# A change to a kernel

A Trainium2 kernel in raw Bass. Each change is traced through the code before it is run; then its result is given, and at the end why.

## The inputs

From the reference program:

~~~python
D_MODEL = 1024
BATCH = 1
SEQ = 256
DEPTH = 2
N_A_LAYERS = DEPTH // 2
N_B_LAYERS = DEPTH - N_A_LAYERS
N_DENSE = (DEPTH + 1) // 2
N_MOE = DEPTH // 2
HGRN_HEADS = 8
HGRN_HEAD_DIM = D_MODEL // HGRN_HEADS
HGRN_CHUNK = 64
NSA_HEADS = 16
NSA_KV_HEADS = 4
NSA_HPG = NSA_HEADS // NSA_KV_HEADS
NSA_HEAD_DIM = D_MODEL // NSA_HEADS
N_BRANCH = 3
CMP_BLOCK = 32
CMP_STRIDE = 16
CMP_HIDDEN = 256
SLC_BLOCK = 64
SLC_TOP = 16
WINDOW = 512
Q_BLOCK = 128
REL_BUCKETS = 32
REL_MAX_DIST = 2048
FFN_DIM = 2816
N_EXPERTS = 8
TOP_K = 2
EXPERT_DIM = 3584
NORM_EPS = 1e-6
NEG_INF = -1e30
FORCE_BONUS = 1e4
kernel_name = "hybrid_hgrn2_nsa_yoco_moe"
_drawn_inputs = setup_inputs
def setup_inputs(seed: int = 0) -> dict:
    key = jax.random.key(seed)
    ks = jax.random.split(key, 32)
    f32 = jnp.float32
    H, dh, G = NSA_HEADS, NSA_HEAD_DIM, NSA_KV_HEADS
    def nrm(k, shape, fan_in):
        return jax.random.normal(k, shape, f32) * fan_in ** -0.5
    def gain(k, shape):
        return 1.0 + 0.02 * jax.random.normal(k, shape, f32)
    return {
        'x': jax.random.normal(ks[0], (BATCH, SEQ, D_MODEL), f32),
        'norm_mix_g': gain(ks[1], (DEPTH, D_MODEL)),
        'norm_ffn_g': gain(ks[2], (DEPTH, D_MODEL)),
        'a_w_in': nrm(ks[3], (N_A_LAYERS, D_MODEL, 4 * D_MODEL), D_MODEL),
        'a_w_out': nrm(ks[4], (N_A_LAYERS, D_MODEL, D_MODEL), D_MODEL),
        'a_onorm_g': gain(ks[5], (N_A_LAYERS, HGRN_HEAD_DIM)),
        'lb_param': 0.1 * jax.random.normal(ks[6], (DEPTH, D_MODEL), f32),
        'kv_norm_g': gain(ks[7], (D_MODEL,)),
        'w_kv': nrm(ks[8], (D_MODEL, N_BRANCH * 2 * G * dh), D_MODEL),
        'k_norm_g': gain(ks[9], (N_BRANCH, dh)),
        'cmp_pos_k': 0.02 * jax.random.normal(ks[10], (CMP_BLOCK, dh), f32),
        'cmp_w1_k': nrm(ks[11], (CMP_BLOCK * dh, CMP_HIDDEN), CMP_BLOCK * dh),
        'cmp_w2_k': nrm(ks[12], (CMP_HIDDEN, dh), CMP_HIDDEN),
        'cmp_pos_v': 0.02 * jax.random.normal(ks[13], (CMP_BLOCK, dh), f32),
        'cmp_w1_v': nrm(ks[14], (CMP_BLOCK * dh, CMP_HIDDEN), CMP_BLOCK * dh),
        'cmp_w2_v': nrm(ks[15], (CMP_HIDDEN, dh), CMP_HIDDEN),
        'b_w_in': nrm(ks[16], (N_B_LAYERS, D_MODEL, H * dh + N_BRANCH * H), D_MODEL),
        'b_w_out': nrm(ks[17], (N_B_LAYERS, H * dh, D_MODEL), H * dh),
        'b_qnorm_g': gain(ks[18], (N_B_LAYERS, dh)),
        'rel_bias': 0.2 * jax.random.normal(ks[19], (REL_BUCKETS, H), f32),
        'ffn_w_gu': nrm(ks[20], (N_DENSE, D_MODEL, 2 * FFN_DIM), D_MODEL),
        'ffn_w_down': nrm(ks[21], (N_DENSE, FFN_DIM, D_MODEL), FFN_DIM),
        'moe_router': nrm(ks[22], (N_MOE, D_MODEL, N_EXPERTS), D_MODEL),
        'moe_w_gu': nrm(ks[23], (N_MOE, N_EXPERTS, D_MODEL, 2 * EXPERT_DIM), D_MODEL),
        'moe_w_down': nrm(ks[24], (N_MOE, N_EXPERTS, EXPERT_DIM, D_MODEL), EXPERT_DIM),
    }
def setup_inputs(seed=0):
    import zlib
    import numpy as np
    out = dict(_drawn_inputs(seed))
    spreads = {}
    factors = {'kv_norm_g': 5.87,
     'k_norm_g': 4.062,
     'cmp_pos_k': 22.76,
     'cmp_pos_v': 35.645,
     'b_qnorm_g': 3.703}
    for name, (base, spread) in spreads.items():
        noise = np.random.default_rng([zlib.crc32(name.encode()), seed]).standard_normal(out[name].shape)
        drawn = base * np.exp(spread * noise) if base else spread * noise
        out[name] = __import__('jax').numpy.asarray(drawn.astype(out[name].dtype))
    for name, factor in factors.items():
        out[name] = (out[name] * factor).astype(out[name].dtype)
    return out
~~~

## The kernel

This version passes the check below. Parts that the changes do not touch are left out, as marked.

~~~python
import math
from contextlib import ExitStack
import numpy as np
import concourse.bass as bass
from concourse import mybir
F32 = mybir.dt.float32
F32R = mybir.dt.float32r
I32 = mybir.dt.int32
U32 = mybir.dt.uint32
ALU = mybir.AluOpType
ACT = mybir.ActivationFunctionType
AX = mybir.AxisListType
P = 128
D = 1024
KC = D // P
T = 256
TT = T // P
BANKS = 8
RING, SLOT = 6, 2048
PAIRS = 3
HEADS_A = 8
CH = 32
NCH = T // CH
PER_TILE = NCH // TT
MID = CH // 2 - 1
FFN = 2816
FK = FFN // P
HB, G, HP, DH = 16, 4, 4, 64
ORDER = tuple(reversed(range(TT)))
CMP, STRIDE, HID = 32, 16, 256
NCMP = T // STRIDE - 1
ROWS_C = HB // 2 * NCMP
BUCKETS, MAXDIST = 32, 2048
# ... lines 34 to 40 stand in the diff
TURNS = -(-T // TILE)
ITEMS = 16
assert E + 2 * T // TILE < ITEMS and TURNS == 3
GROUPS = TILE // 32
WIDE = 1792
TILES = ED // WIDE
QUARTER = WIDE // 4
ROWS_DN = WIDE // P
# ... lines 49 to 55 stand in the diff
ITEM += tile_chunks("up", 1) + tile_chunks("dn", 0, range(KC // 2, KC)) + tile_chunks("dn", 1)
PER_ITEM = len(ITEM)
LAG = 4
KEPT = 6
PARTS, HI_AT, LO_AT = 4, 8, 16
assert PER_ITEM % DEEP == 0
# ... lines 62 to 69 left out
def constants():
# ... lines 71 to 83 left out
    c["own"] = p[:, None] // NCMP == np.arange(HB // 2)[None, :]
    c["seen"] = (p[:, None] + P * np.arange(TT)[None, :]) >= CMP - 1
    return {k: v.astype(np.float32) for k, v in c.items()}
def layout(c):
    at, out = 0, {}
    for k, v in c.items():
        out[k] = (at, v.shape[1])
        at += v.shape[1]
    return out, at
# ... lines 93 to 97 left out
    return win
ROW_MIX, ROW_FFN, ROW_KV, ROW_LB = 0, 2 * KC, 4 * KC, 5 * KC
ROW_O, ROW_Q, ROW_K, ROW_POS = 7 * KC, 7 * KC + 1, 7 * KC + 2, 7 * KC + 5
# ... lines 101 to 106 stand in the diff
        if bank is None:
            bank = among[turn[0] % len(among)]
            turn[0] += 1
        jobs[name] = (bank, used[bank])
        used[bank] += 1
# ... lines 112 to 124 left out
        for tt in range(TT):
# ... lines 126 to 131 left out
    for tt in range(TT):
# ... lines 133 to 149 left out
    for br in (1, 2):
# ... lines 151 to 157 left out
        job(("qsum", b))
    job(("hid",), 2)
    job(("hidT",), 3)
# ... lines 161 to 171 stand in the diff
        job(("OT", n), 5 + n % 2)
    turn[0] = 0
    for b in range(4):
# ... lines 175 to 193 left out
def stream_table():
# ... lines 195 to 204 left out
    raw, pair, slots, pairs = {}, {}, [0] * RING, [0] * PAIRS
    for n, name in enumerate(names):
        raw[name] = (n % RING, slots[n % RING])
        slots[n % RING] += 1
        if name[0] != "w1":
            m = sum(pairs) % PAIRS
# ... lines 211 to 213 left out
def trunk(nc, ins, out):
    J, JBASE, JTURN, JPER = job_table()
    HALVES, RAW, RAW_BASE, PAIR, PAIR_BASE = stream_table()
    CPOS, CWIDTH = layout(constants())
    ctx = ExitStack()
    with ctx:
        def sb(name, shape, dt=F32):
# ... lines 221 to 223 left out
        ring = sb("ring", [P, RING, SLOT])
        with nc.sbuf_tensor("more", [P, 2 * PAIRS, SLOT], F32) as more:
            pass
        w_hi = sb("w_hi", [P, PAIRS, SLOT], F32R)
        w_lo = sb("w_lo", [P, PAIRS, SLOT], F32R)
        with nc.sbuf_tensor("between", [P, 2, KC * T], F32) as between:
# ... lines 230 to 232 left out
        with nc.sbuf_tensor("silu_g", [P, KC, T], F32) as silu_g:
# ... lines 234 to 236 left out
        xn = sb("xn", [P, KC, T])
# ... lines 238 to 247 left out
        with nc.sbuf_tensor("o_hi", [P, KC * T], F32R) as o_hi:
            with nc.sbuf_tensor("o_gap", [P, KC * T], F32):
                with nc.sbuf_tensor("o_lo", [P, KC * T], F32R) as o_lo:
                    pass
        arena = sb("arena", [P, AR])
        ps = ctx.enter_context(nc.psum_tensor("ps", [P, BANKS, 512], F32))
# ... lines 254 to 256 left out
        def K(name):
            at, n = CPOS[name]
            return const[:, at:at + n]
        def area(at, *shape, parts=P):
            n = int(np.prod(shape))
            assert at + n <= AR, (at, n)
            v = arena[0:parts, at:at + n]
            if len(shape) == 1:
                return v
            letters = "abcd"[:len(shape)]
            return v.rearrange(f"p ({' '.join(letters)}) -> p {' '.join(letters)}",
                               **{x: s for x, s in zip(letters[1:], shape[1:])})
        x_in = area(0, TT, D)
        rows = area(2048, P)
        x_sq = area(2176, D)
        x_unit = area(3200, TT, D)
# ... lines 273 to 277 left out
        VA = area(12288, TT, D)
        GA = silu_g[:, :, :].rearrange("p (a k) t -> p a (k t)", a=TT)
# ... lines 280 to 288 left out
        def state(g, a):
            if STATE_AT[g, a] is None:
                return xn[:, 2 * g - 2:2 * g, :].rearrange("p a t -> p (a t)").rearrange("p (h e) -> p h e", e=P)
# ... lines 292 to 296 left out
        biasrow = area(6400, 2 * T, parts=HB)
        OT = xn
        QT = area(0, KC, T)
# ... lines 300 to 305 left out
        BD = area(9088, HB, T)
        VB = area(13664, 2, TT, G * DH)
        GH, GHV = area(14688, 2, G * NCMP), area(13184, 2, HB * NCMP)
        KCT = area(14928, G * NCMP)
        KCZ = area(14988, G, 2, NCMP)
        VCZ = between[0:ROWS_C, 0, KC * T - HB // 2 * P:KC * T].rearrange("p (j n) -> p j n", j=HB // 2)
        gates = area(15244, TT, 3 * HB)
        GB = xn[:, KC - 1, :]
        BOTH = 64 + G * NCMP
        qsq = silu_g
        ksq = [silu_g[:, 4 + 2 * br:6 + 2 * br, :] for br in range(2)]
        kcsq = area(8192, G * NCMP)
        LB = area(4096, KEPT, 2, T)
        PTB = between[:, 1, :].rearrange("p (u n) -> p u n", u=4)
        PC = area(8512, TT, HB, NCMP)
        PCS = area(7168, 3, TT * HB)
        RM = area(7296, TT * HB, 2)
        RS = area(7360, TT * HB, 2)
        RW = area(7424, TT * HB, 2)
        PCT = area(7488, TT, 2, P, parts=ROWS_C)
        acc = area(2048, TT, D)
        x_rows, item_x = area(0, TT, D), area(8000, GROUPS, PIECE)
        squares = area(4096, 4, 512)
        tok_ssq, tok_rstd, tok_part = area(11122, 2, TT), area(11126, TT), area(11128, TT)
        XT = area(8768, GROUPS, KC, 32)
        SU = area(4096, GROUPS, QUARTER)
        HT = [between[:, j, 0:GROUPS * QUARTER].rearrange("p (a b t) -> p a b t", a=GROUPS, t=32) for j in range(TILES)]
# ... lines 333 to 339 stand in the diff
        row_f = area(7488, TT, 2)
        row_at = area(7492, TT, 2).bitcast(U32)
        third_row, row_turn = area(7512, E), area(7520, TT, E)
        row_gap, row_later = area(7504, TT, 1), area(7506, TT, 1)
# ... lines 344 to 358 left out
        bank_free = [sem(f"bank_free{b}") for b in range(BANKS)]
        slot_ready = [sem(f"slot_ready{s}") for s in range(RING)]
# ... lines 361 to 366 left out
        hi_ready = [sem(f"hi_ready{m}") for m in range(PAIRS)]
        lo_ready = [sem(f"lo_ready{m}") for m in range(PAIRS)]
        half_used, w1_used = sem("half_used"), sem("w1_used")
        x_hi_ready, x_lo_ready, hid_hi, hid_lo = sem("x_hi_ready"), sem("x_lo_ready"), sem("hid_hi"), sem("hid_lo")
# ... lines 371 to 385 left out
        gelu_ready, sq_b, rs_b, norm_b, gates_ready = [sem(n) for n in ("gelu_ready", "sq_b", "rs_b", "norm_b", "gates_ready")]
        pc_shift, pc_exp, pc_ready = sem("pc_shift"), sem("pc_exp"), sem("pc_ready")
        row_max, exp_done, weight_ready, p_ready, pv_done = [sem(n) for n in ("row_max", "exp_done", "weight_ready", "p_ready", "pv_done")]
# ... lines 389 to 394 left out
        more_ready = [sem(f"more_ready{s}") for s in range(DEEP - RING)]
        chunk_used, hidden_turned, x_turned = sem("chunk_used"), sem("hidden_turned"), sem("x_turned")
        stored = sem("stored")
        def free_bank(eng, job):
            b, k = J[job]
            if k:
                eng.wait_ge(bank_free[b], k)
            return b
        def filled(eng, job):
            b, k = J[job]
            eng.wait_ge(bank_full[b], k + 1)
            return b
        def evacuated(eng, job):
            b, k = J[job]
            eng.wait_ge(bank_free[b], k + 1)
        def halves_used(eng, name):
            if name[0] == "dn" and name[1] < FFN // 256 - 1:
                eng.wait_ge(half_used, name[1] + 1)
            elif name[0] == "dn":
# ... lines 414 to 421 left out
        SPLIT = [n for n in HALVES if n in PAIR]
        PAIR_USER = {m: [n for n in SPLIT if PAIR[n][0] == m] for m in range(PAIRS)}
# ... lines 424 to 449 left out
        def refill(make, eng, name):
            n = SPLIT.index(name) + PAIRS
# ... lines 452 to 455 left out
        FIRST_FREE = sorted(range(PAIRS), key=lambda m: SPLIT.index(PAIR_USER[m][-1]))
        def users_done(eng, m):
            halves_used(eng, PAIR_USER[m][-1])
# ... lines 459 to 461 left out
            return w_hi[:, m, :], w_lo[:, m, :]
        def chunk_slot(m):
            s = m % DEEP
# ... lines 465 to 471 stand in the diff
            return v
        CHUNK_AT = {name: m for m, name in enumerate(ITEM)}
        FILLS = {m: (kind, j, GROUPS - 1) for m, (kind, j, q) in enumerate(ITEM) if kind != "dn" and q == KC - 1}
        FILLS[PER_ITEM - 1] = ("y", 1)
        ALONE = [m for m in range(PER_ITEM) if m not in FILLS]
        def item_chunk_used(eng, m, i):
# ... lines 478 to 480 left out
            else:
                eng.wait_ge(chunk_used, ALONE.index(m) + 1 + i * len(ALONE))
        def kept(eng, i):
            eng.wait_ge(rows_free, i + 1)
# ... lines 485 to 491 stand in the diff
                filled(eng, ("OT", u // 8))
            else:
                eng.wait_ge(pv_done, u - u // 8 + 1)
        block = ctx.enter_context(nc.Block())
        @block.sync
        def _(sp):
            for tt in range(TT):
                sp.dma_start(x_in[:, tt, :], ins["x"][0, P * tt:P * tt + P, :]).then_inc(x_loaded[tt], 16)
# ... lines 500 to 505 left out
            def slot_read(old):
                if old in PAIR:
                    sp.wait_ge(lo_ready[PAIR[old][0]], PAIR[old][1] + 1)
                elif old[1] % 2 == 0:
                    sp.wait_ge(w1_used, 1)
                else:
                    filled(sp, ("hid",))
            def small_loads():
                def row_load(at, src):
                    sp.dma_start(rows[at:at + src.shape[0], 0:src.shape[1]], src).then_inc(rows_loaded, 16)
                sp.dma_start(const[:, 2 * P:CWIDTH], ins["tables"][:, 2 * P:CWIDTH]).then_inc(const_loaded, 16)
# ... lines 517 to 520 left out
                for half in range(2):
                    for at, src in ((ROW_Q, ins["b_qnorm_g"]), (ROW_K, ins["k_norm_g"])):
                        n = src.shape[0]
                        sp.dma_start(rows[at:at + n, DH * half:DH * half + DH], src).then_inc(rows_loaded, 16)
                row_load(ROW_POS, ins["cmp_pos_k"].rearrange("(a b) d -> a (b d)", b=2))
                row_load(ROW_POS + CMP // 2, ins["cmp_pos_v"].rearrange("(a b) d -> a (b d)", b=2))
                sp.dma_start(w_router[:, :, :], ins["moe_router"][0].rearrange("(k p) e -> p k e", p=P)).then_inc(small_loaded, 16)
                sp.dma_start(w_gate[:, :, :], ins["b_w_in"][0].rearrange("(k p) n -> p k n", p=P)[:, :, D:D + 3 * HB]).then_inc(small_loaded, 16)
                for s, n in enumerate(("cmp_w2_k", "cmp_w2_v")):
                    for twice in range(2):
                        sp.dma_start(w2[:, s, :, twice, :], ins[n].rearrange("(k p) d -> p k d", p=P)).then_inc(small_loaded, 16)
                sp.dma_start(tb[0:BUCKETS, :], ins["rel_bias"]).then_inc(small_loaded, 16)
                sp.dma_start(x_gain[:, :], ins["norm_ffn_g"][1].rearrange("(p k) -> p k", k=KC)).then_inc(small_loaded, 16)
            for n, name in enumerate(HALVES):
                s, _k = RAW[name]
                if n == PAIRS:
                    small_loads()
                if n >= RING:
                    old = HALVES[n - RING]
# ... lines 540 to 543 left out
                if kind in which:
                    sp.dma_start(by_cols, columns(w_in, which[kind] * D + 256 * c, 256)).then_inc(slot_ready[s], 16)
                elif kind == "mixA":
                    sp.dma_start(by_cols, columns(w_out_a, 256 * c, 256)).then_inc(slot_ready[s], 16)
                elif kind in ("ga", "up"):
                    at = (FFN if kind == "up" else 0) + 256 * c
                    sp.dma_start(by_cols, columns(gu, at, 256)).then_inc(slot_ready[s], 16)
                elif kind == "dn":
                    sp.dma_start(by_rows, down[256 * c:256 * c + 256, :].rearrange("(k p) n -> p k n", p=P)).then_inc(slot_ready[s], 16)
                elif kind in ("kv0", "k", "v"):
                    at = 512 * c + (256 if kind == "v" else 0) if kind != "kv0" else 256 * c
                    sp.dma_start(by_cols, columns(kv, at, 256)).then_inc(slot_ready[s], 16)
                elif kind == "qB":
                    sp.dma_start(by_cols, columns(w_b, 256 * c, 256)).then_inc(slot_ready[s], 16)
                elif kind == "w1":
                    w1 = ins["cmp_w1_k" if c < 2 else "cmp_w1_v"].rearrange("(a k p) n -> a p k n", a=2, p=P)
                    sp.dma_start(by_cols, w1[c % 2]).then_inc(slot_ready[s], 16)
                else:
                    sp.dma_start(by_cols, columns(w_out_b, 256 * c, 256)).then_inc(slot_ready[s], 16)
            evacuated(sp, ("down", 3))
            for n in range(E + 2 * T // TILE):
                sp.dma_start(item_rows.ap()[n], hT[0:TILE, 0:KC // 2, :].rearrange("p c t -> p (c t)")).then_inc(rows_set, 16)
            e_gu, e_down = ins["moe_w_gu"][0], ins["moe_w_down"][0]
            def load_item(i, e, slot_free):
                w_gu = e_gu[bass.ds(e, 1)].rearrange("o (p k) n -> p (o k) n", p=P)
                w_dn = e_down[bass.ds(e, 1)].rearrange("o (j p r) d -> p (o j) (r d)", j=TILES, p=P)
                for m, (kind, j, q) in enumerate(ITEM):
                    v, ready, _before = chunk_slot(m)
                    slot_free(m, i)
                    if kind == "dn":
                        sp.dma_start(v, w_dn[:, j, WIDE * q:WIDE * q + WIDE]).then_inc(ready, 16)
                    else:
                        at = (ED if kind == "up" else 0) + WIDE * j
                        sp.dma_start(v, w_gu[:, q, at:at + WIDE]).then_inc(ready, 16)
            def after_dense(m, i):
# ... lines 579 to 586 stand in the diff
                n, i = (m - DEEP, i) if m >= DEEP else (m - DEEP + PER_ITEM, i - 1)
                item_chunk_used(sp, n, i)
            load_item(0, 0, after_dense)
            with sp.Fori(1, E) as i:
                load_item(i, i, after_item)
            sp.wait_ge(routed, 1)
            n_items = sp.value_load(route[0:1, ITEMS:ITEMS + 1], min_val=E, max_val=ITEMS - 1)
            with sp.If(n_items > E):
                with sp.Fori(E, n_items) as i:
                    e = sp.value_load(route[0:1, bass.ds(i, 1)], min_val=0, max_val=E - 1)
                    load_item(i, e, after_item)
            for tt in range(TT):
                sp.wait_ge(combined, tt + 1)
                sp.dma_start(out[0, P * tt:P * tt + P, :], acc[:, tt, :]).then_inc(stored, 16)
            sp.wait_ge(stored, 16 * TT)
        @block.gpsimd
        def _(pool):
# ... lines 604 to 619 left out
            def add_squares(s):
                pool.wait_ge(squared, 4 * s)
                pool.tensor_tensor(xn[:, 0:4, :], xn[:, 0:4, :], xn[:, 4:8, :], ALU.add).then_inc(pool_added, 1)
                pool.wait_ge(pool_added, s)
                pool.tensor_tensor(xn[:, 0:2, :], xn[:, 0:2, :], xn[:, 2:4, :], ALU.add).then_inc(squares_added, 1)
# ... lines 625 to 633 left out
            pool.tensor_tensor(w_gate[:, :, :], w_gate[:, :, :], mix_gain.unsqueeze(2).to_broadcast([P, KC, 3 * HB]), ALU.mult).then_inc(gate_folded, 1)
# ... lines 635 to 637 left out
            pool.dma_start(scratch.ap().rearrange("p h x -> h p x"),
                           biasrow[:, 0:row].unsqueeze(1).to_broadcast([HB, COPIES, row])).then_inc(rows_out, 16)
            add_squares(2)
            pool.wait_ge(rows_out, 16)
            for p in range(0, P, COPIES):
                pool.dma_start(BD[p:p + COPIES, :, :], bass.AP(scratch, P - 1 - p, [[HB * row - 1, COPIES], [row, HB], [1, T]])).then_inc(bias_in, 16)
# ... lines 644 to 656 left out
            def by_parity(keys, half, br, r):
                return keys[half, br, :, :].rearrange("p (j r) t -> p r j t", r=2)[:, r, :, :]
            for br in range(2):
                pool.wait_ge(keys_scaled, br + 1)
# ... lines 661 to 667 stand in the diff
            steps = [0]
            def link(ins_):
                steps[0] += 1
                ins_.then_inc(pool_step, 1)
                pool.wait_ge(pool_step, steps[0])
# ... lines 673 to 767 left out
        def _(act):
            steps = [0]
            def link(ins_):
                steps[0] += 1
                ins_.then_inc(act_step, 1)
                act.wait_ge(act_step, steps[0])
# ... lines 774 to 784 left out
            def square_all():
                for b in range(4):
                    act.activation(xn[:, 2 * b:2 * b + 2, :], hT[:, 2 * b:2 * b + 2, :], ACT.Square).then_inc(squared, 1)
            def token_factors(s):
# ... lines 789 to 791 left out
                act.activation(rstd[:, :], ps[:, b, 0:T], ACT.Ln, bias=eps[:, :], scale=1.0 / D).then_inc(bank_free[b], 1)
# ... lines 793 to 936 left out
            for b in range(4):
# ... lines 938 to 940 left out
                act.activation(qsq[:, 2 * b:2 * b + 2, :], QT[:, 2 * b:2 * b + 2, :], ACT.Square).then_inc(query_squared, 1)
# ... lines 942 to 970 left out
            for s in range(len(units) + LAG):
                if s < len(units):
                    w = P * (units[s][0] + 1)
                    for br in range(2):
# ... lines 975 to 979 left out
                        act.activation(v, v, ACT.Exp, bias=RM[:, s, br:br + 1], scale=-1.0, accum_out=RS[:, s, br:br + 1]).then_inc(exp_done, 1)
# ... lines 981 to 987 left out
                if s in CMP_AT:
                    tt = CMP_AT.index(s)
                    act.wait_ge(pc_shift, ORDER.index(tt) + 1)
# ... lines 991 to 1024 left out
            for tt in range(TT):
                act.activation(tok_rstd[:, tt:tt + 1], tok_ssq[:, 1, tt:tt + 1], ACT.Ln, bias=tok_part[:, tt:tt + 1], scale=1.0 / D).then_inc(act_step, 1)
# ... lines 1027 to 1060 left out
        def _(dve):
            steps = [0]
            def link(ins_):
                steps[0] += 1
                ins_.then_inc(dve_step, 1)
                dve.wait_ge(dve_step, steps[0])
# ... lines 1067 to 1079 left out
            for c in range(KC):
# ... lines 1081 to 1084 left out
                if c % 2 == 1:
                    last.then_inc(x_lo_ready, 1)
            def x_lo_of(v):
                x_pieces[0] += 1
                dve.wait_ge(x_hi_ready, x_pieces[0])
                dve.tensor_tensor(x_lo[:, v[0]], v[1], x_hi[:, v[0]].bitcast(F32), ALU.subtract).then_inc(x_lo_ready, 1)
# ... lines 1091 to 1094 left out
            def scaled_lo(gain):
                for b in range(4):
# ... lines 1097 to 1101 left out
                    last.then_inc(x_lo_ready, 1)
# ... lines 1103 to 1139 left out
            def states(tt, a):
                dve.wait_ge(dec_ready, a + 1)
                for c in range(PER_TILE):
# ... lines 1143 to 1147 left out
                    for n in range(4):
                        at = (4 * a + n) * NCH + g
# ... lines 1150 to 1152 left out
            def gated_heads(b):
                a = b // 2
                evacuated(dve, ("g", b))
                for tt in range(TT):
                    k = filled(dve, ("O", tt, a))
                    for h in (2 * b, 2 * b + 1):
                        at = HEADS_A * tt + h
# ... lines 1160 to 1165 left out
            def heads_lo(b):
                x_pieces[0] += 1
                dve.wait_ge(x_hi_ready, x_pieces[0])
                dve.scalar_tensor_tensor(o_lo[:, 512 * b:512 * b + 512], ps[:, 6 + b % 2, :], cols[:, ROW_O:ROW_O + 1],
                                         o_hi[:, 512 * b:512 * b + 512].bitcast(F32), ALU.mult, ALU.subtract).then_inc(x_lo_ready, 1)
# ... lines 1171 to 1201 left out
            def residual(name):
                for b in range(4):
# ... lines 1204 to 1208 left out
                    if name == "mixB" and b == 2:
                        dve.wait_ge(tok_squared, 2)
                        dve.tensor_scalar(tok_part, tok_ssq[:, 0, :], 1.0 / D, EPS, ALU.mult, ALU.add).then_inc(tok_part_ready, 1)
# ... lines 1212 to 1237 left out
            dve.tensor_copy(biasrow, ps[0:HB, k, :]).then_inc(bank_free[k], 1)
# ... lines 1239 to 1247 left out
            for br in (1, 2):
# ... lines 1249 to 1257 left out
                for par in range(2):
                    half = slice(DH * par, DH * par + DH)
                    last = dve.scalar_tensor_tensor(KT[half, br - 1, :, :].rearrange("p (j r) t -> p r j t", r=2)[:, par],
                                                    key_scaled[half, br - 1, :, :], cols[half, ROW_K + br:ROW_K + br + 1],
                                                    ksq[br - 1][half], ALU.mult, ALU.mult)
                last.then_inc(keys_scaled, 1)
            def query_scaled(b):
                k = filled(dve, ("qB", b))
                dve.tensor_tensor(QT[:, 2 * b:2 * b + 2, :], by_token(k), per_token, ALU.mult).then_inc(bank_free[k], 1)
            query_scaled(0)
            refill(make_lo, dve, ("qB", 0))
            for s in range(2):
                dve.wait_ge(shifted, 16 * 8)
                for g in range(G):
                    src = X2[:, s, g, :]
                    src = bass.AP(src.tensor, src.offset, [src.ap[0], [2, CMP // 2], [STRIDE, NCMP]])
                    at = ROW_POS + s * CMP // 2
                    dve.tensor_tensor(RC[:, s, :, NCMP * g:NCMP * g + NCMP], src,
                                      cols[:, at:at + CMP // 2].unsqueeze(2).to_broadcast([P, CMP // 2, NCMP]),
# ... lines 1277 to 1280 left out
            link(dve.tensor_scalar(gates, gates, 1.0, None, ALU.add))
            link(dve.reciprocal(gates, gates))
            link(dve.tensor_scalar(cols[:, ROW_Q:ROW_Q + 1], cols[:, ROW_Q:ROW_Q + 1], DH ** -0.5, None, ALU.mult))
            for b in range(4):
# ... lines 1285 to 1287 left out
                dve.scalar_tensor_tensor(QT[:, v, :], QT[:, v, :], cols[:, ROW_Q:ROW_Q + 1], qsq[:, v, :], ALU.mult, ALU.mult).then_inc(norm_b, 1)
            def biased(s):
                tt, h = units[s]
                w = P * (tt + 1)
                k = filled(dve, ("L", s))
# ... lines 1293 to 1299 stand in the diff
                    else:
                        last.then_inc(bank_free[k], 1)
            dve.wait_ge(bias_in, 16 * P // COPIES)
            for n in range(3):
# ... lines 1304 to 1306 left out
            def cmp_scores(tt):
                pc = PC[:, tt, :, :]
                mx = PCS[:, 0, HB * tt:HB * tt + HB]
# ... lines 1310 to 1313 left out
                k = filled(dve, ("LC", tt))
                dve.tensor_tensor(pc[:, :, 0:reach], ps[:, k, 0:HB * NCMP].rearrange("p (h m) -> p h m", m=NCMP)[:, :, 0:reach],
                                  bass.AP(BD.tensor, BD.offset + ends, [BD.ap[0], [T, HB], [STRIDE, reach]]),
                                  ALU.add).then_inc(bank_free[k], 1)
                evacuated(dve, ("LC", tt))
                link(dve.reduce_max(mx, pc, AX.X))
                dve.tensor_sub(pc, pc, mx.unsqueeze(2).to_broadcast([P, HB, NCMP])).then_inc(pc_shift, 1)
            def cmp_weights(tt):
                pc = PC[:, tt, :, :]
                sm, wt = PCS[:, 1, HB * tt:HB * tt + HB], PCS[:, 2, HB * tt:HB * tt + HB]
                dve.wait_ge(pc_exp, ORDER.index(tt) + 1)
                link(dve.reduce_sum(sm, pc, AX.X))
                link(dve.reciprocal(wt, sm))
# ... lines 1327 to 1333 stand in the diff
                    dve.tensor_copy(PCT[:, tt, :, :], ps[0:ROWS_C, k, 0:T].rearrange("p (a t) -> p a t", a=2)).then_inc(bank_free[k], 1)
                if s == 1:
                    dve.wait_ge(rs_b, 7)
                    evacuated(dve, ("kc",))
                    dve.wait_ge(keys_zero, 1)
                    for par in range(2):
                        half = slice(DH * par, DH * par + DH)
                        last = dve.scalar_tensor_tensor(KCZ[half, :, par, :], KCT[half].rearrange("p (g n) -> p g n", g=G), cols[half, ROW_K:ROW_K + 1],
                                                        kcsq[half].rearrange("p (g n) -> p g n", g=G), ALU.mult, ALU.mult)
                    last.then_inc(norm_b, 1)
                if s == 4:
                    k = filled(dve, ("vc",))
                    wide = [ROWS_C, HB // 2, DH]
# ... lines 1347 to 1352 left out
                    lo_part(dve, ("mixB", 2), s - LO_AT)
                if 2 < s < len(units):
                    biased(s)
                if s in CMP_AT:
# ... lines 1357 to 1372 stand in the diff
            residual("mixB")
            k = filled(dve, ("logits",))
            dve.tensor_copy(lg, ps[:, k, 0:TT * E].rearrange("p (a e) -> p a e", a=TT)).then_inc(bank_free[k], 1)
            evacuated(dve, ("logits",))
# ... lines 1377 to 1386 left out
            dve.tensor_copy(acc[:, 0, 512:D], ps[:, HTOK[1], :]).then_inc(bank_free[HTOK[1]], 1)
# ... lines 1388 to 1407 left out
            dve.reciprocal(tw[:, :, 1:2], tw[:, :, 1:2]).then_inc(top_sig, 1)
# ... lines 1409 to 1446 left out
        def _(pe):
            ident, ones, halves = K("ident"), K("ones"), K("halves")
            def mm(o, w, x, start, stop, **kw):
                return pe.matmul(o, w, x, start=start, stop=stop, **kw)
# ... lines 1451 to 1493 left out
            def project(name, wait_x):
# ... lines 1495 to 1497 left out
                def sweep(weights, part, first, final):
                    for m in range(2):
                        for c in range(KC):
                            if wait_x and m == 0 and c % 2 == 0 and weights is w_hi:
                                pe.wait_ge(x_lo_ready if part else x_hi_ready, x_pieces[0] + c // 2 + 1)
# ... lines 1503 to 1555 left out
            def chunk_scores():
# ... lines 1557 to 1560 left out
                for tt in range(TT):
                    for h in range(HEADS_A):
                        at = CH * (HEADS_A * tt + h)
# ... lines 1564 to 1586 left out
            def heads_turned(b):
                if b >= 2:
                    pe.wait_ge(x_lo_ready, 4 + b - 1)
# ... lines 1590 to 1628 left out
            def down(j):
                pair = pair_ready(pe, ("dn", j))
                pe.wait_ge(hid_lo, j + 1)
                for k in range(2):
                    first, final = j == 0 and k == 0, j == FFN // 256 - 1 and k == 1
                    h = [hid[:, j % 2, part, T * k:T * k + T] for part in range(2)]
                    for m in range(KC):
                        b = J[("down", m // 2)][0]
                        w = [v[:, D * k + P * m:D * k + P * m + P] for v in pair]
# ... lines 1638 to 1642 left out
            for j in range(FFN // 256 + 1):
# ... lines 1644 to 1648 left out
                if j == 1:
                    for n in range(4):
                        free_bank(pe, ("down", n))
# ... lines 1652 to 1654 left out
            b = free_bank(pe, ("biasw",))
            mm(ps[0:HB, b, :], tb[:, :], OH[:, 0:2 * T], True, True).then_inc(bank_full[b], 1)
# ... lines 1657 to 1659 left out
            for br in (1, 2):
# ... lines 1661 to 1663 left out
                b = free_bank(pe, ("ksum", br))
                mm(ps[:, b, :], halves, ksq[br - 1], True, True).then_inc(bank_full[b], 1)
            pe.wait_ge(gate_folded, 1)
            b = free_bank(pe, ("gate",))
# ... lines 1668 to 1672 left out
            for n in range(4):
                pe.wait_ge(query_squared, n + 1)
                b = free_bank(pe, ("qsum", n))
                mm(ps[:, b, :], halves, qsq[:, 2 * n:2 * n + 2, :], True, True).then_inc(bank_full[b], 1)
            def cmp_scores(tt, piece):
                pe.wait_ge(norm_b, 5)
                b = J[("LC", tt)][0] if piece else free_bank(pe, ("LC", tt))
                for j in range(HB // 4 * piece, HB // 4 * piece + HB // 4):
                    last = mm(ps[:, b, 2 * NCMP * j:2 * NCMP * j + 2 * NCMP], QT[:, j, P * tt:P * tt + P],
                              KCZ[:, 2 * j // HP, :, :], True, True)
                if piece:
                    last.then_inc(bank_full[b], 1)
            def scores(u):
                tt, h = units[u]
# ... lines 1687 to 1696 stand in the diff
                b = free_bank(pe, ("PCT", tt))
                for a in range(2):
                    last = pe.transpose(ps[0:ROWS_C, b, P * a:P * a + P], PC[:, tt, 8 * a:8 * a + 8, :].rearrange("p h n -> p (h n)"), ident)
                last.then_inc(bank_full[b], 1)
            def turned(u):
                tt = units[u][0]
                pe.wait_ge(p_ready, u + 1)
                pe.wait_ge(p2_ready, u + 1)
                b = free_bank(pe, ("PT", u)) if turned_with(u) == u else J[("PT", turned_with(u))][0]
                for br in range(2):
                    for s in range(tt + 1):
                        at = P * ((tt + 1) * br + s) + T * (u - turned_with(u))
                        last = pe.transpose(ps[:, b, at:at + P], LB[:, u % KEPT, br, P * s:P * s + P], ident)
                if tt or u % 2 == 1:
                    last.then_inc(bank_full[b], 1)
            def values(u):
                tt, h = units[u]
                g = h // HP
                b = J[("OT", u // 8)][0]
                if u % 8 == 0:
                    free_bank(pe, ("OT", u // 8))
                evacuated(pe, ("PCT", tt))
                evacuated(pe, ("vc",))
                out_at = P * (h // 2 % 4)
                mm(ps[:, b, out_at:out_at + P], VCZ[:, h // 2, :], PCT[:, tt, h // 8, :], True, False, skip_group_check=True)
                for n in range(2):
                    evacuated(pe, ("PT", turned_with(u + n)))
                for br in range(2):
                    for s in range(tt + 1):
                        at = P * ((tt + 1) * br + s)
                        final = br == 1 and s == tt
                        for n in range(2):
                            last = mm(ps[DH * n:DH * n + DH, b, out_at:out_at + P], VB[:, br, s, DH * g:DH * g + DH],
                                      PTB[:, (u + n) % 4, at:at + P], False, final, skip_group_check=True)
# ... lines 1731 to 1733 left out
            b = free_bank(pe, ("hid",))
            for half in range(2):
                w = [raw_arrived(pe, ("w1", 2 * s + half)).rearrange("p (k n) -> p k n", n=HID) for s in range(2)]
                for k in range(CMP // 4):
                    for s in range(2):
                        last = mm(ps[64 * s:64 * s + G * NCMP, b, 0:HID], RC[:, s, CMP // 4 * half + k, :], w[s][:, k, :],
                                  half == 0 and k == 0, half == 1 and k == CMP // 4 - 1, skip_group_check=True)
                last.then_inc(w1_used if half == 0 else bank_full[b], 1)
# ... lines 1742 to 1744 left out
            b = free_bank(pe, ("hidT",))
# ... lines 1746 to 1749 left out
            b = free_bank(pe, ("kc",))
            for m in range(2):
                last = mm(ps[:, b, 0:G * NCMP], w2[:, 0, m, :, :].rearrange("p a d -> p (a d)"), GH[:, m, :], m == 0, m == 1)
            last.then_inc(bank_full[b], 1)
            evacuated(pe, ("hidT",))
            b = free_bank(pe, ("vc",))
            for a in range(2):
                for m in range(2):
                    last = mm(ps[0:ROWS_C, b, DH * a:DH * a + DH], GHV[:, m, ROWS_C * a:ROWS_C * a + ROWS_C], w2[:, 1, m, 0, :], m == 0, m == 1)
# ... lines 1759 to 1761 left out
            mm(ps[:, b, 0:G * NCMP], halves, kcsq, True, True).then_inc(bank_full[b], 1)
# ... lines 1763 to 1800 left out
            logits(range(KC // 2, KC)).then_inc(bank_full[J[("logits",)][0]], 1)
# ... lines 1802 to 1806 left out
            mm(ps[:, b, 2 * E:3 * E], ones, mask[:, 1, :], False, True, skip_group_check=True).then_inc(bank_full[b], 1)
# ... lines 1808 to 1820 left out
            def item_products(i):
# ... lines 1822 to 1836 left out
                def down_row(j, r):
                    first, final = j == 0 and r == 0, j == TILES - 1 and r == ROWS_DN - 1
                    for a in range(GROUPS):
# ... lines 1840 to 1842 left out
                        at = PIECE * (a % 2)
# ... lines 1844 to 1887 left out
~~~

## The check

Each version is built for the chip and then run in the instruction-level simulator with its race detector on. The run must end, and the outputs must be finite and agree with the reference within bounds. A version can fail by a data race, a semaphore race, a deadlock, NaN or inf, wrong values, a read of memory that it has not written, or a refusal by the build. The simulator fills memory that was never written with NaN and refuses most reads of bytes that still belong to an earlier tile. The race detector takes semaphore waits and drains, with what follows from them, as order. Queue order serves between TensorE's matmuls and transposes, except in the row-tile case below; on another engine it does not order a compute instruction's write after an earlier compute instruction's read, whatever the distance. It also counts as data races, when nothing orders them, two engines on one PSUM bank and 32-partition quadrant, reads included; two matmuls from different row tiles of one tiling mode into one bank and quadrant; and two Pool instructions in which different Q7 cores both read or both write the same 16 partitions, the cores being counted from each operand's start partition. A wait on an engine's compute instruction covers its earlier compute instructions. Most reads of SBUF or PSUM bytes last written under another tensor's name are refused, padding included.

## Change 1, to the kernel above

~~~diff
--- before.py
+++ after.py
@@ -34,7 +34,6 @@
 COPIES = 16
 NEG = -1e30
 HUGE = 3.0e38
-BY_VECTOR = (0,)
 E, ED = 8, 3584
 EK = ED // P
 TILE = 96
@@ -49,7 +48,7 @@
 PIECE = D // 4
 PIECES = WIDE // PIECE
 assert WIDE * TILES == ED and PIECE * PIECES == WIDE and ROWS_DN * D == KC * WIDE
-DEEP = 12
+DEEP, ONCE = 16, 4
 def tile_chunks(kind, j, qs=range(KC)):
     return [(kind, j, q) for q in qs]
 ITEM = tile_chunks("gate", 0) + tile_chunks("up", 0) + tile_chunks("gate", 1) + tile_chunks("dn", 0, range(KC // 2))
@@ -101,6 +100,8 @@
 ROWS = ROW_POS + 2 * CMP * DH // P
 def turned_with(u):
     return u - u % 2 if ORDER[u // HB] == 0 else u
+def logits_at(u):
+    return u // 2 % 2 * T if u >= HB else 0
 def job_table():
     used, jobs, turn = [0] * BANKS, {}, [0]
     def job(name, bank=None, among=range(BANKS)):
@@ -161,11 +162,16 @@
     job(("kc",), 7)
     job(("vc",), 6)
     job(("kcsum",), 5)
-    for tt in ORDER:
-        job(("LC", tt), 7)
-        job(("PCT", tt), 7)
     for u in range(TT * HB):
-        job(("L", u), (0, 1, 4)[u % 3])
+        if u in (0, HB):
+            job(("LC", ORDER[u // HB]), 7 - u // HB)
+            job(("PCT", ORDER[u // HB]), 7 - u // HB)
+        if u < HB // 2:
+            job(("L", u), (0, 1, 4)[u % 3])
+        elif u < HB:
+            job(("L", u), (4, 0, 1, 7)[u % 4])
+        else:
+            job(("L", u), u % 2)
         if turned_with(u) == u:
             job(("PT", u), 2 + (u // 2 if ORDER[u // HB] == 0 else u) % 2)
     for n in range(TT * 2):
@@ -333,7 +339,9 @@
         yt = area(6144, GROUPS, PIECE)
         x_mark = area(7536, 1)
         sel = area(7168, TT, TILE)
-        picked_rows = [[area(11400 + 2048 * a + D * tt, D) for a in range(2)] for tt in range(TT)]
+        picked_rows = [[area(11400 * a + D * tt, D) for a in range(2)] for tt in range(TT)]
+        late_slots = [v[:, :, :].rearrange("p k t -> p (k t)")[:, 0:WIDE] for v in (silu_g, xn)]
+        late_slots += [area(11400 + WIDE * n, WIDE) for n in range(2)]
         at_row, row_hit = area(7424, TT, E), area(7440, TT, 2, E)
         first_row, second_row = area(7472, E), area(7480, E)
         spare = area(7500, 1)
@@ -465,7 +473,10 @@
             if s < RING:
                 return ring[:, s, 0:WIDE], slot_ready[s], RAW_BASE[s]
             s -= RING
-            return more[:, FIRST_FREE[s // 2] + PAIRS * (s % 2), 0:WIDE], more_ready[s], 0
+            if s < ONCE:
+                return late_slots[s], more_ready[s], 0
+            at = s - ONCE
+            return more[:, FIRST_FREE[at // 2] + PAIRS * (at % 2), 0:WIDE], more_ready[s], 0
         def chunk_arrived(eng, m, i):
             v, ready, before = chunk_slot(m)
             eng.wait_ge(ready, 16 * (before + m // DEEP + 1) + i * (16 * PER_ITEM // DEEP))
@@ -485,7 +496,7 @@
         def bank_count(name, i):
             b, k = JTURN[name]
             return b, JBASE[b] + k + i * JPER[b]
-        CMP_AT = [4 + HB // 2 * ORDER.index(tt) for tt in range(TT)]
+        CMP_AT = [4 + HB // 4 * ORDER.index(tt) for tt in range(TT)]
         units = [(tt, h) for tt in ORDER for h in range(HB)]
         def pv_release(eng, u):
             if u % 8 == 7:
@@ -579,8 +590,12 @@
                 if m < RING:
                     old = [n for n in HALVES if RAW[n][0] == m][-1]
                     slot_read(old)
+                elif m == RING:
+                    sp.wait_ge(norm_b, 4)
+                elif m < RING + ONCE:
+                    sp.wait_ge(x_lo_ready, 24)
                 elif m < DEEP:
-                    users_done(sp, FIRST_FREE[(m - RING) // 2])
+                    users_done(sp, FIRST_FREE[(m - RING - ONCE) // 2])
                 else:
                     item_chunk_used(sp, m - DEEP, 0)
             def after_item(m, i):
@@ -661,7 +676,7 @@
                 pool.dma_start(by_parity(KT, low, br, 1), by_parity(KT, high, br, 1)).then_inc(keys_copied, 16)
                 pool.dma_start(by_parity(KT, high, br, 0), by_parity(KT, low, br, 0)).then_inc(keys_copied, 16)
             for u, (tt, h) in enumerate(units):
-                pool.wait_ge(weight_ready, u + 1)
+                pool.wait_ge(weight_ready, u // 2 + 1)
                 v = LB[:, u % KEPT, 1, 0:P * (tt + 1)]
                 pool.tensor_scalar(v, v, RW[:, u, 1:2], None, ALU.mult).then_inc(p2_ready, 1)
             pool.wait_ge(counted, 1)
@@ -1293,7 +1308,7 @@
                 if s >= KEPT:
                     filled(dve, ("PT", turned_with(s - KEPT)))
                 for br in range(2):
-                    last = dve.tensor_tensor_reduce(LB[:, s % KEPT, br, 0:w], ps[:, k, w * br:w * br + w], BD[:, h, T - w:T], -1.0, HUGE,
+                    last = dve.tensor_tensor_reduce(LB[:, s % KEPT, br, 0:w], ps[:, k, logits_at(s) + w * br:logits_at(s) + w * br + w], BD[:, h, T - w:T], -1.0, HUGE,
                                                     ALU.add, ALU.min, RM[:, s, br:br + 1])
                     if br == 0:
                         last.then_inc(row_max, 1)
@@ -1327,7 +1342,7 @@
                 link(dve.scalar_tensor_tensor(wt, gates[:, tt, :].rearrange("p (h b) -> p h b", b=3)[:, :, 0],
                                               K("seen")[:, tt:tt + 1], wt, ALU.mult, ALU.mult))
                 dve.tensor_tensor(pc, pc, wt.unsqueeze(2).to_broadcast([P, HB, NCMP]), ALU.mult).then_inc(pc_ready, 1)
-            for s in range(len(units) + 1):
+            for s in range(len(units) + 2):
                 if s - 3 in CMP_AT:
                     tt = CMP_AT.index(s - 3)
                     k = filled(dve, ("PCT", tt))
@@ -1357,16 +1372,17 @@
                     cmp_scores(CMP_AT.index(s))
                 if s - 1 in CMP_AT:
                     cmp_weights(CMP_AT.index(s - 1))
-                if s >= 1:
-                    u = s - 1
+                if s >= 3 and s % 2 == 1:
+                    u = s - 3
                     tt, h = units[u]
-                    dve.wait_ge(exp_done, 2 * u + 2)
-                    link(dve.reciprocal(RW[:, u, :], RS[:, u, :]))
-                    dve.tensor_tensor(RW[:, u, :], RW[:, u, :], gates[:, tt, 3 * h + 1:3 * h + 3], ALU.mult).then_inc(weight_ready, 1)
-                    dve.wait_ge(weight_ready, u + 1)
-                    for br in BY_VECTOR:
-                        v = LB[:, u % KEPT, br, 0:P * (tt + 1)]
-                        dve.tensor_scalar(v, v, RW[:, u, br:br + 1], None, ALU.mult).then_inc(p_ready, 1)
+                    dve.wait_ge(exp_done, 2 * u + 4)
+                    link(dve.reciprocal(RW[:, u:u + 2, :], RS[:, u:u + 2, :]))
+                    by_head = gates[:, tt, 3 * h:3 * h + 6].rearrange("p (n b) -> p n b", b=3)
+                    dve.tensor_tensor(RW[:, u:u + 2, :], RW[:, u:u + 2, :], by_head[:, :, 1:3], ALU.mult).then_inc(weight_ready, 1)
+                    dve.wait_ge(weight_ready, u // 2 + 1)
+                    for n in range(2):
+                        v = LB[:, (u + n) % KEPT, 0, 0:P * (tt + 1)]
+                        dve.tensor_scalar(v, v, RW[:, u + n, 0:1], None, ALU.mult).then_inc(p_ready, 1)
             pv_release(dve, len(units) - 3)
             input_lo(OT)
             dve.wait_ge(rows_set, 16 * (E + 2 * T // TILE))
@@ -1687,10 +1703,12 @@
                 w = P * (tt + 1)
                 pe.wait_ge(norm_b, h // 4 + 1)
                 for n in range(2):
-                    free_bank(pe, ("L", u + n))
+                    b, k = J[("L", u + n)]
+                    pe.wait_ge(bank_free[b], k - 1 if u > HB else k)
                 for n in range(2):
                     half, b = slice(DH * n, DH * n + DH), J[("L", u + n)][0]
-                    mm(ps[:, b, 0:2 * w].rearrange("p (b t) -> p b t", b=2), QT[half, h // 2, P * tt:P * tt + P],
+                    at = logits_at(u + n)
+                    mm(ps[:, b, at:at + 2 * w].rearrange("p (b t) -> p b t", b=2), QT[half, h // 2, P * tt:P * tt + P],
                        KT[half, 0:2, h // HP, 0:w], True, True).then_inc(bank_full[b], 1)
             def cmp_turned(tt):
                 pe.wait_ge(pc_ready, ORDER.index(tt) + 1)
~~~

### Trace

1. Hunks in order.
- `BY_VECTOR` removed.
- `DEEP, ONCE = 16, 4`: 16 chunk slots, 10 `more_ready` semaphores.
- `logits_at(u)`: column offset 0 or 256 for u >= 16.
- `job_table`: LC/PCT on bank 7 (tt=1) and bank 6 (tt=0); L jobs on banks (0,1,4), then (4,0,1,7), then u % 2.
- `picked_rows` moved to 0 and 11400; `late_slots` over `silu_g`, `xn`, arena 11400 and 13192.
- `chunk_slot`: slots 6..9 are late slots, 10..15 are `more`.
- `CMP_AT` becomes [8, 4].
- `after_dense`: new waits on `norm_b` >= 4 and `x_lo_ready` >= 24.
- Pool waits `weight_ready` >= u//2+1.
- `biased` reads at `logits_at(s)`.
- Vector loop runs to 33; weights are made per pair of units.
- `scores`: `bank_free` wait of k-1 for u > 16; output at `logits_at`.

2. Constants. `ITEM`: gate 0, up 0, gate 1 give 24, half of dn 0 gives 4, then 8 + 4 + 8 = 20; `PER_ITEM` = 48, and 48 % 16 = 0. `16 * PER_ITEM // DEEP` = 48, three loads of 16 per slot per item. `at` runs 0..5, so `FIRST_FREE[0..2]`, matching `(m - RING - ONCE) // 2` for m = 10..15. The assert holds.

3. Bank table. `ORDER` = (1, 0): units 0..15 have tt=1, w=256; units 16..31 have tt=0, w=128.
- u 0..7: banks 0,1,4,0,1,4,0,1.
- u 8..15: banks 4,0,1,7,4,0,1,7.
- u 16..31: even on bank 0, odd on bank 1.
Bank 0 order: L0, L3, L6, L9, L13, L16, L18, ... Each pair (u, u+1) falls on two different banks, so the two row tiles (`QT[half]` at partitions 0 and 64) of one `scores` call never share a bank. From u=16 bank 0 always gets n=0 and bank 1 n=1, so L18 and L16 are the same row tile and queue order serves between those matmuls.

4. Weight pairs. s=3: u=0, waits `exp_done` >= 4, two per unit for units 0 and 1. s=33: u=30, waits 64 = 2*32. `by_head` takes 6 gate columns from 3h with h even, view [P,2,3], slice 1:3 is [P,2,2] like `RW[:, u:u+2, :]`. `weight_ready` reaches 16; Pool at u=31 waits 16. `p_ready` rises twice per pair, 32 in all, and `turned(u)` waits u+1. The reciprocal is `link`ed and the `weight_ready` wait precedes the scaling. Counts agree.

5. Does the delayed weighting deadlock `biased`? `biased(s)` waits on PT of `turned_with(s - 6)`. For s=7: PT(1) needs `p_ready` 2, issued at step 3. For s=22: `turned_with(16)` = 16, filled by `turned(17)`, needing `p_ready` 18 from step 19. On the Vector queue every such increment precedes the wait. The TensorE loop that orders `scores`, `turned` and `values` is left out, as is the Scalar loop's PT evacuation, so a cycle through them cannot be traced.

6. Bank 7: kc, LC1, PCT1, L11, L15. `cmp_scores(1)` on Vector at s=4 frees LC1, the PCT1 copy at s=7 frees PCT1, and `scores(10)` waits for that count with k. Bank 6: vc, LC0, PCT0, then OT jobs (`5 + n % 2`, n=1). vc is read at s=4, LC0 at s=8, PCT0 copied at s=11, all ahead of `values(8)`, which does `free_bank(pe, ("OT", 1))`. The jobs are entered in the table in that order. These banks stay guarded by full counts.

7. The k-1 wait. Let a be the k of L16 on bank 0; L13 has a-1, L18 has a+1, L20 has a+2.
- `scores(14)`: waits k on banks 1 and 7.
- `scores(16)`: `u > HB` is false; waits `bank_free[0]` >= a, L13 evacuated. Writes columns 0..255 (`16 // 2 % 2` = 0).
- `scores(18)`: waits `bank_free[0]` >= a, already met by L13's evacuation. Writes `ps[:, 0, 256:512]`, all 128 partitions.
- `biased(16)` on Vector: after `filled(("L",16))` reads `ps[:, 0, 0:128]` and `ps[:, 0, 128:256]`; only its second instruction raises `bank_free[0]` to a+1.
- `scores(30)`: waits for L26 only, writes 256:512 while `biased(28)` reads 0:256.
The bytes are disjoint and the buffer two back is guarded, so values would be right. The bank is the same.

8. Does another wait order `biased(16)` before the L18 matmul, or after it? After: `biased(16)` waits `bank_full[0]` >= a+1, which L16's matmul meets; nothing on L18. Before: the other printed waits in `scores(18)` are `norm_b` >= 1 and `bank_free[1]` >= k-1, which for L19 is L17's k, the evacuation of L14. That covers Vector instructions up to `biased(14)`. An indirect order would need TensorE to run `turned(v)` before `scores(18)` with `p_ready` raised after `biased(16)`. At step s the Vector queue issues `biased(s)` and then weights for s-3, s-2; the first weights after `biased(16)` are at s=17, units 14 and 15, and `biased(17)` also precedes them. So `turned(14)` would have to precede `scores(18)`. The loop that sets this order is left out. In the printed lines no wait closes the gap, and even such an order would have to hold on every pair up to 30.

9. What the overlap is. The Trainium skill, page "PSUM — Partial Sum Buffer", states that two engines on one bank and 32-partition quadrant collide even at disjoint columns, that colliding readers mostly get wrong data, and that guarding must go by bank, not by address. The check counts such a pair as a data race. The L18 matmul and the `biased(16)` reads span all four quadrants of bank 0; L19 and `biased(17)` do the same on bank 1. The race is present at each pair from u=18.

10. Late slots, briefly. Slot 6 (`silu_g` = `qsq`, `ksq`) waits `norm_b` >= 4, the last `qsq` reader at b=3; the last `ksq` readers are earlier on that Vector queue and covered. 1792 of 2048 columns fit. Slots 7..9 wait `x_lo_ready` >= 24: `xn` = `OT`, read by `input_lo(OT)`, and arena 11400..14984, overlapping `BD` (9088..13184), `GHV`, `VB`, `GH`, `KCT`. Whether 24 is the count after `input_lo(OT)` rests on left-out lines. `squares` aliases arena 4096, `tok_ssq`, `tok_rstd` and `tok_part` end at 11130, none of these reaches 11400. Later users of `silu_g` and `xn` in the expert phase are not printed.

11. `picked_rows`: a=0 at 0..2048 over `x_rows`, a=1 at 11400..13448 over slots 8 and 9; `acc` starts at 2048, untouched. The gather lines and their waits are left out.

12. Weighing. No space is added and no new operand form is illegal, so the build should accept it. No cycle shows in the printed waits. The bank conflict of steps 7 to 9 comes in the attention phase, ahead of the possible faults of steps 10 and 11 apart from the slot 6 load, which is closed. The expected first failure is the TensorE write of L18 unordered against the Vector read of L16 in PSUM bank 0.

Verdict before the run: it fails with a data race (chance of passing: 14 in 100).

### Result

The version failed with a data race.

~~~text
PsumBankConflict: PSUM bank conflict (core 0): PE WRITE(ps) and the earlier DVE READ(ps) both use PSUM bank 0, partitions 0-31, and nothing orders them: the earlier instruction is DVE instruction #411 and engine PE is only synchronized with DVE instructions through #407.
Prior Instruction I-3160 : DVE TENSOR_TENSOR_REDUCE_ADD_MIN out=[dt.float32@arena_set+6400:[[15500, 128], [1, 128]], dt.float32@arena_set+7329:[[15500, 128], [1, 1]]] in=[dt.float32@ps_set+128:[[4096, 128], [1, 128]], dt.float32@arena_set+9216:[[15500, 128], [1, 128]], 300000000000000000000000000000000000000, -1] isa_opcode=174 verify=True op_name=TENSOR_TENSOR_REDUCE_ADD_MIN rd1_en=True subdim=0 shape=CustomDveShape.TTSS imm2=0.0 row=1 perf_max=0 stateful=False 
Current Instruction I-7503 :  PE Matmult wait:S[bank_free1]>=20 out=[dt.float32@ps_set+256:[[4096, 128], [1, 256]]] in=[dt.float32@arena_set+2048:[[15500, 64], [1024, 2], [1, 128]], dt.float32@arena_set+256:[[15500, 64], [1, 128]]] start_tensor_calc=True stop_tensor_calc=True tile_size=(64, 128) tile_position=(0, 0)  update:S[bank_full0]++1
~~~

## Trying a fix

Steps 7 to 9 found it: the PE write at `ps_set+256` is L18, DVE #411 is the second read of `biased(16)`, and `bank_free1>=20` is L19's `k - 1`. Both pair waits need the full count `k`; column offsets cannot separate engines within a bank.

~~~diff
--- before.py
+++ after.py
@@ -1704,6 +1704,5 @@
                 pe.wait_ge(norm_b, h // 4 + 1)
                 for n in range(2):
-                    b, k = J[("L", u + n)]
-                    pe.wait_ge(bank_free[b], k - 1 if u > HB else k)
+                    free_bank(pe, ("L", u + n))
                 for n in range(2):
                     half, b = slice(DH * n, DH * n + DH), J[("L", u + n)][0]
~~~

With `free_bank`, L18 and L19 follow the last reads of L16 and L17, and likewise up to L31. The new risk is a cycle: `biased(17)` needs PT(11). At least eight Vector instructions separate `biased(14)` from #411, so synchronization through #407 likely means `turned(12)` already ran. That makes a deadlock unlikely. The late-slot count 24 and the moved `picked_rows` rest on left-out lines and may hide a second fault. Chance of passing: 72 in 100.

The patched version passed the check.

The run confirms the full count as a cure, with no deadlock; the patched version was not run on a chip. It gives up the overlap of a matmul with the read of its bank's other half; the `logits_at` offsets remain, now needless. The printed lines do not settle "at least eight": they make seven Vector instructions between certain, and `lo_part(dve, ("mixB", 2), s - LO_AT)`, whose condition is left out, may add to them at step 16. That `turned(12)` ran by then was a guess at left-out lines.

## Why change 1 failed

The deciding rule is in the Trainium skill, page "PSUM — Partial Sum Buffer": two engines on one bank and quadrant collide even at disjoint columns. Before the change, `free_bank` protected these lines by waiting for the full k. On a chip an overlap in time would raise `PSUM_COLLISION` and mostly give the reader wrong data, by that page (not run).

The trace in hindsight. Steps 7 to 9 decided it. Step 7's "values would be right" is false for a chip: colliding readers mostly get wrong data, as step 9 then states. Step 8 left the TensorE loop order open; the message settles it for the reported pair. Step 8's "would need" is too narrow: an increment that another engine makes after waiting on `biased(16)`, such as a PT evacuation awaited in `values`, could also have ordered the pair; the message says that nothing does. Step 9's "at each pair from u=18" rested on that left-out loop; only u=18 is reported. Steps 5, 6, 10 and 11 rested partly on left-out lines; no second fault was named, and the patched version keeps the paired weights, late slots and `picked_rows` with no simulator objection.

To carry over. When a change double-buffers matmul outputs by column halves of one PSUM bank and lowers the bank-free wait by one, check whether another engine may still read or write the other half: the guard must go by bank and quadrant, not by address.
